# A change to a kernel

A Trainium2 kernel in raw Bass. Each change is traced through the code before it is run; then its result is given, and at the end why.

## The inputs

From the reference program:

~~~python
D_MODEL = 2048
BATCH = 1
SEQ = 256
DEPTH = 2
N_META = 16
N_A = DEPTH // 2
N_B = DEPTH - N_A
HG_KDIM = 128
HG_HEADS = D_MODEL // HG_KDIM
HG_FDIM = HG_HEADS * HG_KDIM
HG_VDIM = D_MODEL // HG_HEADS
CHUNK = 64
FOX_HEADS = 16
FOX_HDIM = D_MODEL // FOX_HEADS
Q_BLOCK = 128
EPS = 1e-6
MASK_VALUE = -1e30
DEPTH_2 = 1
D_MIX = D_MODEL
CONV_CH = D_MIX // 2
HEAD_DIM = 64
N_Q_HEADS = (D_MIX - CONV_CH) // HEAD_DIM
N_KV_HEADS = 2
GQA_GROUP = N_Q_HEADS // N_KV_HEADS
ATTN_CH = N_Q_HEADS * HEAD_DIM
KV_CH = N_KV_HEADS * HEAD_DIM
IN_COLS = 2 * CONV_CH + ATTN_CH + 2 * KV_CH
CONV_K = 31
WINDOW = 128
BLOCK = 128
ROT_DIM = HEAD_DIM // 4
ROPE_THETA = 500000.0
N_KEYS = 128
N_EXPERTS = N_KEYS * N_KEYS
PEER_HEADS = 8
PEER_KEY_DIM = 256
PEER_HALF = PEER_KEY_DIM // 2
PEER_TOPK = 16
PEER_CHUNK = 128
_drawn_inputs = setup_inputs
def setup_inputs(seed=0):
    out = dict(first_inputs(seed))
    for name, value in second_inputs(seed + 1).items():
        if name != "x":
            out[name + "_2"] = value
    return out
def setup_inputs(seed=0):
    import zlib
    import numpy as np
    out = dict(_drawn_inputs(seed))
    spreads = {}
    factors = {'gamma_lb': 3.989,
     'a_out_norm': 2.921,
     'kv_norm': 5.494,
     'fox_b_f': 3.08,
     'fox_k_norm': 7.097,
     'b_norm': 5.394,
     'b_q_norm': 7.122,
     'norm1_g_2': 9.299,
     'conv_ln_g_2': 28.96,
     'conv_ln_b_2': 30.04,
     'q_norm_g_2': 31.841,
     'k_norm_g_2': 32.836,
     'attn_sinks_2': 57.656,
     'norm2_g_2': 21.488,
     'b_in_2': 8.0,
     'conv_dw_b_2': 8.0}
    for name, (base, spread) in spreads.items():
        noise = np.random.default_rng([zlib.crc32(name.encode()), seed]).standard_normal(out[name].shape)
        drawn = base * np.exp(spread * noise) if base else spread * noise
        out[name] = __import__('jax').numpy.asarray(drawn.astype(out[name].dtype))
    for name, factor in factors.items():
        out[name] = (out[name] * factor).astype(out[name].dtype)
    return out
~~~

## The kernel

This version passes the check below. Parts that the changes do not touch are left out, as marked.

~~~python
from contextlib import ExitStack
import numpy as np
import concourse.bass as bass
from concourse import mybir
ALU = mybir.AluOpType
ACT = mybir.ActivationFunctionType
F32 = mybir.dt.float32
F32R = mybir.dt.float32r
BF16 = mybir.dt.bfloat16
U32 = mybir.dt.uint32
I32 = mybir.dt.int32
AX_X = mybir.AxisListType.X
P = 128
D = 2048
KT = D // P
META = 16
SEQ = 256
L = META + SEQ
# ... lines 19 to 24 left out
CONV_T = 8
TAPS = 31
HD = 64
PEER_HEADS = 8
TOPK = 16
SLOTS = PEER_HEADS * TOPK
GROUPS = SEQ // P
# ... lines 32 to 36 left out
T_BOUT = T_QZ + 2 * HEADS
T_CONV = T_BOUT + KT
T_SWK = T_CONV + 2 * CONV_T
T_SWV = T_SWK + 1
# ... lines 41 to 54 stand in the diff
for _name, _n in (("a_norm", KT), ("gamma0", KT), ("gamma1", KT), ("a_out_norm", HEADS), ("kv_norm", KT),
                  ("k_norm", HEADS), ("b_norm", KT), ("q_norm", HEADS), ("norm1", KT), ("b_in", 26),
# ... lines 57 to 61 left out
CONSTS = {}
# ... lines 63 to 73 left out
def constants():
    c = np.zeros((P, N_CONSTS), np.float32)
    def put(name, a):
        at, n = CONSTS[name]
# ... lines 78 to 84 left out
    for base in (0, HD):
# ... lines 86 to 118 left out
def static(v):
    return isinstance(v, int)
def need(eng, sem, value):
    if not static(value) or value > 0:
        eng.wait_ge(sem, value)
def within(i, n):
    return not static(i) or 0 <= i < n
class Chain:
    def __init__(self, eng, sem):
        self.eng, self.sem, self.base, self.n = eng, sem, 0, 0
    def link(self, ins):
        ins.then_inc(self.sem, 1)
        self.n += 1
        self.eng.wait_ge(self.sem, self.base + self.n)
    def run(self, body, full, count, tail):
        for i in range(full + 1):
            before = self.n
            body(i)
        per = self.n - before
        total = self.base + self.n
        with self.eng.Fori(full + 1, count) as i:
            self.base, self.n = total + (i - (full + 1)) * per, 0
            body(i)
            assert self.n == per
        self.base, self.n = total + (count - full - 1) * per, 0
        for i in range(count, count + tail):
            body(i)
# ... lines 146 to 154 stand in the diff
        t = Tile.__new__(Tile)
        t.k = T_CONV if static(self.n) and self.n == T_PEERQ - 1 else self.k + 1
        t.q = (self.q + 1) % 4
        t.m = self.m + (self.q == 3)
        t.n = self.n + 1
        return t
def build(nc, hT_in, params_in, consts_in, masks_in, pos_in, keys_in, w_in, u_in, v_in, out):
    with ExitStack() as ctx:
        def sem(name):
            return ctx.enter_context(nc.semaphore(name))
        def tensor(stack, name, shape, dt=F32, **kw):
            return stack.enter_context(nc.sbuf_tensor(name, shape, dt, **kw))
        params = tensor(ctx, "params", [P, N_PARAMS])
        consts = tensor(ctx, "consts", [P, N_CONSTS])
        rinv = tensor(ctx, "rinv", [P, L])
# ... lines 170 to 186 left out
        xb = (tensor(ctx, "xb_hi", [P, KT, L], F32R), tensor(ctx, "xb_lo", [P, KT, L], F32R))
# ... lines 188 to 191 left out
        bank = [ctx.enter_context(nc.psum_tensor(f"bank{i}", [P, 512], F32)) for i in range(8)]
# ... lines 193 to 196 left out
                tensor(st, "g_" + name, [P, L]) for name in ("qr", "fr", "vr", "zr", "qs", "fg", "kk", "zs", "sq_q",
                                                             "sq_f", "sq_z", "logf", "cum", "dmid", "dlast", "e_mid",
                                                             "e_nmid", "e_cum", "e_last", "qi", "ki", "qe", "ks",
                                                             "osq", "lnv", "rn", "on", "mm"))
# ... lines 201 to 261 left out
        e.iota = tensor(ctx, "e_iota", [P, SUBKEYS], BF16)
        SPREAD_BYTES = STEP * (SUBKEYS + 4 * SEG)
# ... lines 264 to 271 left out
        with ExitStack() as st:
            st.enter_context(nc.sbuf_tensor("e_skip", [P, SPREAD_BYTES + 2 * SEQ], F32))
# ... lines 274 to 280 stand in the diff
            r.keys = tensor(st, "r_keys", [P, 2 * PEER_HEADS, P])
            r.qT = tensor(st, "r_qT", [P, SEQ])
# ... lines 283 to 296 stand in the diff
            at = PARAMS[name][0]
            return params[0:rows, bass.ds(at + j, n)]
        def con(name, rows=P):
            at, n = CONSTS[name]
            return consts[0:rows, at:at + n]
        token_at = {nc.scalar: 0, nc.vector: 0, nc.gpsimd: 0}
        def lone(eng):
            token_at[eng] = (token_at[eng] + 1) % 8
            k = 8 * list(token_at).index(eng) + token_at[eng]
            if eng is nc.scalar:
                eng.activation(token[:, k:k + 1], con("one"), ACT.Copy)
            elif eng is nc.vector:
                eng.memset(token[:, k:k + 1], 0.0)
            else:
                eng.tensor_tensor(token[:, k:k + 1], con("one"), con("one"), ALU.add)
        def at3(t, j, cols=slice(None)):
            return t[:, bass.ds(j, 1), cols]
        def one3(ap):
            return ap.rearrange("p (a n) -> p a n", a=1)
# ... lines 316 to 318 left out
        w_lo_done = [sem("w_lo_done0"), sem("w_lo_done1")]
        halves_done = sem("halves_done")
        evacuated = sem("evacuated")
# ... lines 322 to 335 left out
        def split_hi(act, t):
            act.wait_ge(w_loaded[t.q], 16 * t.m + 16)
            for half in range(2):
                need(act, halves_done, 2 * t.n + half - 3 if not static(t.n) or t.n not in RESUMED else 2 * T_CONV)
                act.activation(whi[:, (2 * t.q + half) % 4, :], raw[:, t.q, half * 1024:(half + 1) * 1024],
                               ACT.Copy).then_inc(w_hi_done, 1)
        def split_lo(eng, t, half):
            eng.wait_ge(w_hi_done, 2 * t.k + half + 1)
# ... lines 344 to 353 stand in the diff
                    te.wait_ge(x_split, SPLITS[t.n] - (8 if half == 0 else 0))
                slot = (2 * t.q + half) % 4
                for k in range(8):
                    kk = half * 8 + k
                    hi, lo = whi[:, slot, k * P:(k + 1) * P], wlo[:, slot, k * P:(k + 1) * P]
                    te.matmul(ps, hi, x[0][:, kk, cols], start=(kk == 0), stop=False)
                    te.matmul(ps, hi, x[1][:, kk, cols], start=False, stop=False)
                    last = te.matmul(ps, lo, x[0][:, kk, cols], start=False, stop=(kk == KT - 1))
                last.then_inc(halves_done, 1)
        RESUMED = (T_PEERQ, T_PEERQ + 1)
        def project_fp32(te, t, x, n):
            te.wait_ge(evacuated, t.n - 1)
            te.wait_ge(w_loaded[t.q], 16 * t.m + 16)
            ps = bank[t.q % 2][:, 0:n]
# ... lines 368 to 372 left out
        def landed(eng, t):
            eng.wait_ge(halves_done, 2 * t.n + 2)
        def proj_ps(t, n):
            return bank[t.q % 2][:, 0:n]
# ... lines 377 to 385 left out
        def out_tensor(te, ch, spec):
            base, x, cols, _, _, _ = spec
            n = cols.stop - cols.start
            if base == T_WOUT:
                te.wait_ge(S.cm, CONV_T)
                te.wait_ge(S.m, NQ)
            def body(i):
                for s in range(4):
                    if base == T_WOUT:
                        project_fp32(te, Tile(base, i, s), x, n)
                    else:
                        project(te, Tile(base, i, s), x, slice(0, n))
# ... lines 398 to 400 left out
            te.matmul(SUM[:, 0:n], con("ones"), root[:, 0:n], start=True, stop=True).then_inc(sum_done, 1)
# ... lines 402 to 408 left out
        def out_scalar(act, ch, spec):
            base, _, cols, gain, y, _ = spec
            n = cols.stop - cols.start
            def body(i):
                for s in range(4):
# ... lines 414 to 416 left out
                    if within(j - 1, KT):
                        act.wait_ge(evacuated, t.n)
# ... lines 419 to 437 left out
        def out_vector(ve, ch, spec, halves):
            base, _, cols, gain, y, nroot = spec
            n = cols.stop - cols.start
            def body(i):
                for s in range(4):
                    j, t = out_steps(base, i, s)
                    if within(j - 1, KT):
                        ve.wait_ge(halves_done, 2 * t.n)
                        ve.tensor_tensor(at3(hT, j - 1, cols), one3(bank[(t.q + 3) % 4 % 2][:, 0:n]),
                                         at3(hT, j - 1, cols), ALU.add).then_inc(evacuated, 1)
# ... lines 448 to 473 left out
            def body(i):
                for s in range(4):
                    if splits_next(base, 4 * i + s):
                        for half in halves:
                            split_lo(po, Tile(base, i, s).next(), half)
# ... lines 479 to 484 left out
        masks_f, masks_c, masks_r = sem("masks_f"), sem("masks_c"), sem("masks_r")
# ... lines 486 to 506 left out
        B_VT, B_KT, B_AT, B_DS, B_O = bank[3], bank[4], bank[5], bank[6], bank[7]
# ... lines 508 to 515 left out
        def hgrn_tensor(te, ch):
# ... lines 517 to 524 left out
            def body(h):
# ... lines 526 to 553 left out
                if within(p, HEADS):
# ... lines 555 to 560 left out
                    for chs in ((0, 1, 3), (2, 4)):
                        for c_ in chs:
                            cs, rows, n = span(c_)
                            if c_ < NCH:
                                ds = te.matmul(B_DS[:, c_ * P:(c_ + 1) * P], g.kst[rows, n, :], g.v[rows, n, :],
# ... lines 566 to 737 left out
            def body(h):
                for s in range(4):
                    split_lo(po, Tile(T_HGRN, h, s).next(), 1)
# ... lines 741 to 748 left out
            def body(i):
                for u in range(2):
                    h = 2 * i + u
                    if within(h, HEADS):
                        project(te, Tile(T_KV, i, 2 * u), xa, cols_all)
                        project(te, Tile(T_KV, i, 2 * u + 1), xa, cols_all)
                        te.wait_ge(ksq_done, h + 1)
                        need(te, krn_done, h)
                        if static(h) and h == 0:
                            te.wait_ge(root_done, 2)
                        te.matmul(SUM[:, 0:L], con("ones"), f.ksq[:], start=True, stop=True).then_inc(ksum_done, 1)
# ... lines 760 to 835 left out
            def body(i):
                for s in range(4):
                    split_lo(po, Tile(T_KV, i, s).next(), 1)
# ... lines 839 to 1014 left out
            def body(i):
                for s in range(4):
                    t = Tile(T_CONV, i, s)
                    if static(t.n) and t.n == T_CONV:
                        te.wait_ge(xn1_done, KT)
                    project_fp32(te, t, xn1, SEQ)
            ch.run(body, 0, CONV_T // 2, 0)
        def conv_scalar(act, ch):
            def body(i):
                for u in range(2):
                    j = 2 * i + u
                    if within(j - 1, CONV_T):
                        act.wait_ge(evacuated, Tile(T_CONV, i, 2 * u).n)
                        need(act, hconv_done, j - 1)
                        act.activation(c.sg[:], c.gr[:], ACT.Sigmoid, bias=par("b_in", CONV_T + j - 1))\
                            .then_inc(csig_done, 1)
                    if within(j - 1, CONV_T):
                        side_products(act, j)
# ... lines 1033 to 1100 left out
            def body(i):
                for s in range(4):
                    if s % 2 and within(2 * i + s // 2 - 1, CONV_T):
                        side_sum(po, 2 * i + s // 2)
            ch.run(body, 1, CONV_T // 2, 0)
        NQ = 8
        NSLOT = 2 + NQ
        S = Named()
# ... lines 1109 to 1263 left out
        def swa_vector(ve, ch):
            for s in range(NSLOT + 6):
# ... lines 1266 to 1292 left out
                if s == 2:
                    landed(ve, Tile(T_SWV, 0, 0))
                    ve.tensor_tensor(c.vr[:], proj_ps(Tile(T_SWV, 0, 0), SEQ), rinv[:, 0:SEQ], ALU.mult)\
                        .then_inc(evacuated, 1)
# ... lines 1297 to 1301 left out
                if 0 <= j < NQ:
# ... lines 1303 to 1305 left out
                    ve.tensor_tensor(c.qr[:], proj_ps(tq, SEQ), rinv[:, 0:SEQ], ALU.mult).then_inc(evacuated, 1)
# ... lines 1307 to 1336 left out
                if 0 <= j < NQ:
                    ve.wait_ge(S.o, j + 1)
                    ve.tensor_copy(xn2[:, CONV_T + j, :], B_RO[:, SEQ:2 * SEQ]).then_inc(S.m, 1)
# ... lines 1340 to 1359 left out
                if 0 <= j < NQ:
                    ve.wait_ge(S.ex, j + 1)
# ... lines 1362 to 1368 left out
                if s - 1 in CONV_SLOTS:
                    k = CONV_SLOTS.index(s - 1)
                    ve.wait_ge(S.csig, k + 1)
                    ve.tensor_tensor(xn2[:, k, :], c.cys[k % 2], c.csig[:], ALU.mult).then_inc(S.cm, 1)
        def rotary(ve, ch, src, dst, done):
            ve.tensor_tensor(dst[:], src[:], c.cos[:], ALU.mult)
            ch.link(ve.tensor_tensor(c.t1[:], B_RO[:, 0:SEQ], c.sin[:], ALU.mult))
            ve.tensor_tensor(dst[:], dst[:], c.t1[:], ALU.add).then_inc(done, 1)
        S.q_f_k = sem("s_k_f")
        c.csqs = [c.csq[:], c.acc[:]]
        c.cys = [c.cy[:], c.sg[:]]
        S.soft, S.csig = sem("s_soft"), sem("s_csig")
        def swa_pool(po, ch):
            for s in range(NSLOT):
                if s == 0:
                    side_sum(po, CONV_T)
        R = Named()
# ... lines 1386 to 1465 stand in the diff
                .then_inc(R.soft, 1)
            ve.wait_ge(R.soft, 2)
            ch.link(ve.tensor_reduce(r.st[:, 0, :], g4, AX_X, ALU.add))
            ch.link(ve.reciprocal(r.st[:, 1, :], r.st[:, 0, :]))
# ... lines 1470 to 1500 stand in the diff
        spread, spread_in = sem("spread"), sem("spread_in")
        gelu_done, coef_done = sem("gelu_done"), sem("coef_done")
        coef_hi_done, coef_split = sem("coef_hi_done"), sem("coef_split")
        flushed, stored = sem("flushed"), sem("stored")
        STEPS = SEQ // STEP
        def slots_tensor(te, ch):
            te.wait_ge(R.soft, 3)
            te.wait_ge(R.top, 16)
# ... lines 1509 to 1513 left out
        def slots_scalar(act, ch):
            act.wait_ge(slots_tr, 1)
            for w in range(2):
                act.activation(e.slots[:, w, :, :],
                               bank[3][:, w * SEQ:(w + 1) * SEQ].rearrange("p (a b) -> p a b", b=1)
                               .broadcast_to([P, SEQ, 2]), ACT.Copy)
# ... lines 1520 to 1527 stand in the diff
            half = j % 2 if j < AHEAD else 0
            return bank[up_bank(j)][:, half * SEQ:(half + 1) * SEQ]
        UP_FIRST = (3, 0)
# ... lines 1531 to 1538 left out
        def spread_step(te, g_, q):
            b, at = q % 2, q + g_ * STEPS
            te.wait_ge(cols_set, at + 1)
            need(te, spread_in, at - 1)
            if g_ and q < 2:
                te.wait_ge(flushed, 8 * (g_ - 1) + FLUSHED_AT[3 + b] + 1)
            for k in range(STEP):
                ps = S_BANKS[b][:, k * SEG:(k + 1) * SEG]
                for w in range(3):
                    last = te.matmul(ps, e.row[:, b, k, :], e.col[:, b, w, k, :], start=(w == 0), stop=(w == 2))
            last.then_inc(spread, 1)
        def up_project(te, t, ps):
            for half in range(2):
                te.wait_ge(w_lo_done[half], t.k + 1)
# ... lines 1553 to 1560 left out
        def up_tensor(te, ch, g_):
            for j in range(16):
                if j == UP_FIRST[0] and g_ == 0:
                    slots_tensor(te, ch)
                t = Tile(T_U[g_], j // 4, j % 4)
                if j >= AHEAD:
# ... lines 1567 to 1589 stand in the diff
                if j == UP_FIRST[0] and g_ == 0:
                    slots_scalar(act, ch)
# ... lines 1592 to 1597 left out
                for k in late_of(g_, j):
                    gelu(act, g_, k, k % 2)
# ... lines 1600 to 1620 stand in the diff
                             ALU.is_equal)
            ve.wait_ge(one_set, at + 1)
# ... lines 1623 to 1628 left out
        def keys(at, n):
            return e.iota[:, at:at + n].rearrange("p (t n b) -> p t n b", t=1, b=2).broadcast_to([P, STEP, n // 2, 2])
        def per_token(ap, n):
            return ap.rearrange("p t (n b) -> p t n b", n=1).broadcast_to([P, STEP, n // 2, 2])
        def gate_parts(ve, ch):
# ... lines 1634 to 1640 stand in the diff
            ch.link(ve.tensor_tensor(e.rest[:, 1, :], e.rest[:, 0, :], e.gates[:, 1, :, 0], ALU.subtract))
            ch.link(ve.tensor_copy(e.gates[:, 2, :, :], twice(e.rest[:, 1, :])))
        def both_lo(ve, t):
            for half in range(2):
# ... lines 1645 to 1662 stand in the diff
                flush(ve, g_ - 1)
            for j in range(16):
                steps, late = steps_of(g_, j), late_of(g_, j)
                for q in steps[:2]:
                    if q >= 2 or g_ == 0:
                        operands(ve, g_, q)
                if g_ or j >= UP_FIRST[0]:
# ... lines 1670 to 1675 stand in the diff
                    hidden(ve, g_, k)
                    if n:
                        gated(ve, g_, k - 1)
                if late:
                    gated(ve, g_, late[-1])
            def body(i):
# ... lines 1682 to 1700 stand in the diff
            te.wait_ge(evacuated, T_V[g_] - g_ * SEG)
# ... lines 1702 to 1704 left out
            def body(i):
                for s in range(4):
# ... lines 1707 to 1709 left out
                    for half in range(2):
                        te.wait_ge(w_lo_done[half], t.k + 1)
                        slot = (2 * t.q + half) % 4
                        for k in range(8):
                            kk = half * 8 + k
                            ps = bank[kk // 2][:, kk % 2 * SEQ:(kk % 2 + 1) * SEQ]
# ... lines 1716 to 1721 left out
            ch.run(body, 0, SEG // 4 - 1, 1)
# ... lines 1723 to 1729 stand in the diff
                    j, t = 4 * i + s, Tile(T_V[g_], i, s)
                    if within_all(t.next(), i):
                        split_hi(act, t.next())
                    if within(j + 1, SEG):
                        act.wait_ge(halves_done, 2 * t.n)
                        lone(act)
                        coef_hi(j + 1, (s + 1) % 2)
# ... lines 1737 to 1743 left out
            def body(i):
                for s in range(4):
                    j, t = 4 * i + s, Tile(T_V[g_], i, s)
                    if within_all(t.next(), i):
                        both_lo(ve, t.next())
                    if within(j + 1, SEG):
                        coef_lo(j + 1, (s + 1) % 2)
            ch.run(body, 0, SEG // 4 - 1, 1)
        def flush(ve, g_):
            ve.wait_ge(halves_done, 2 * (T_V[g_] + SEG))
            for b in FLUSHED_AT:
                h2 = hT[:, 2 * b:2 * b + 2, cols_q]
                need(ve, flushed, 8 * g_)
                ve.tensor_tensor(h2, bank[b][:].rearrange("p (a b) -> p a b", a=2), h2, ALU.add).then_inc(flushed, 1)
        IN_ALL = 16 * 7
        @block.sync
        def _(sp):
# ... lines 1761 to 1769 left out
            def split(n):
                for half in range(2):
                    sp.wait_ge(w_lo_done[half], n - 3)
            def used(n):
                sp.wait_ge(halves_done, 2 * n - 6)
            def split_late(n):
                for half in range(2):
                    sp.wait_ge(w_lo_done[half], n - 3 - NATIVE)
# ... lines 1778 to 1795 left out
            weights(T_CONV + 4, T_PEERQ + 4, w_tile, used)
# ... lines 1797 to 1803 stand in the diff
                sp.dma_start(out[:, 2 * b:2 * b + 2, :], hT[:, 2 * b:2 * b + 2, cols_q]).then_inc(stored, 16)
            sp.wait_ge(stored, 16 * 8)
        @block.tensor
        def _(te):
# ... lines 1808 to 1817 left out
            te.wait_ge(masks_r, 16)
# ... lines 1819 to 1823 left out
        def _(act):
# ... lines 1825 to 1832 left out
            act.dma_start(c.mask[:], masks_in[:, TAB_H + MASK_F:]).then_inc(masks_c, 16)
# ... lines 1834 to 1841 stand in the diff
                down_scalar(act, ch, g_)
# ... lines 1843 to 1862 left out
        def _(po):
# ... lines 1864 to 1870 left out
            swa_pool(po, ch)
# ... lines 1872 to 1879 stand in the diff
    a = {k: np.asarray(v) for k, v in inputs.items()}
    def cols(v):
        return v.reshape(-1, P).T
    def tiles(w):
        n = w.shape[1] // P
        return w.reshape(KT, P, n, P).transpose(2, 1, 0, 3).reshape(n, P, D)
# ... lines 1886 to 1893 left out
    w2, b2 = a["w_in_2"], a["b_in_2"]
# ... lines 1895 to 1905 stand in the diff
        at, n = PARAMS[name]
# ... lines 1907 to 1927 left out
    cst, msk = constants()
# ... lines 1929 to 1936 stand in the diff
    args = [nc.dram_tensor("in_" + k, v.shape, mybir.dt.from_np(v.dtype), kind="ExternalInput").ap()
# ... lines 1938 to 1942 left out
~~~

## The check

Each version is built for the chip and then run in the instruction-level simulator with its race detector on. The run must end, and the outputs must be finite and agree with the reference within bounds. A version can fail by a data race, a semaphore race, a deadlock, NaN or inf, wrong values, a read of memory that it has not written, or a refusal by the build. The simulator fills memory that was never written with NaN and refuses most reads of bytes that still belong to an earlier tile.

## Change 1, to the kernel above

~~~diff
--- before.py
+++ after.py
@@ -41,14 +41,18 @@
 T_SWQ = T_SWV + 1
 T_WOUT = T_SWQ + 8
 T_PEERQ = T_WOUT + KT
-TILES = T_PEERQ + 2 * PEER_HEADS
+EARLY = 32
+TILES = T_PEERQ + 2 * PEER_HEADS + EARLY
 NATIVE = T_PEERQ - T_CONV
 SUBKEYS = 128
 SEGS = 2
 SEG = SUBKEYS // SEGS
-T_U = [TILES + 2 * SEG * n for n in range(SEGS)]
-T_V = [t + SEG for t in T_U]
-TILES_ALL = TILES + 2 * SUBKEYS
+N_UP = (SEG - EARLY, SEG)
+UP_AT = (EARLY, 0)
+UP_BEFORE = (0, SEG - EARLY)
+T_U = [TILES, TILES + N_UP[0] + SEG]
+T_V = [T_U[g] + N_UP[g] for g in range(SEGS)]
+TILES_ALL = T_V[1] + SEG
 STEP = 8
 PARAMS = {}
 _at = 0
@@ -146,9 +150,9 @@
 class Named:
     pass
 class Tile:
-    def __init__(self, base, i, s):
+    def __init__(self, base, i, s, turn=4):
         self.q = (base + s) % 4
-        self.m = i + (base + s) // 4
+        self.m = i * (turn // 4) + (base + s) // 4
         self.n = 4 * self.m + self.q
         self.k = self.n - (NATIVE if base >= T_PEERQ else 0)
     def next(self):
@@ -274,7 +278,7 @@
             e.coef = tensor(st, "e_coef", [P, SEG, SEQ])
         r = Named()
         with ExitStack() as st:
-            st.enter_context(nc.sbuf_tensor("r_skip", [P, SPREAD_BYTES + 2 * SEQ], F32))
+            st.enter_context(nc.sbuf_tensor("r_skip", [P, SPREAD_BYTES + 2 * SEQ + EARLY * SEQ], F32))
             e.e1 = tensor(st, "e_e1", [P, GROUPS, SLOTS])
             e.e2 = tensor(st, "e_e2", [P, GROUPS, SLOTS])
             e.gate = tensor(st, "e_gate", [P, GROUPS, SLOTS])
@@ -283,14 +287,13 @@
             r.work = tensor(st, "r_work", [P, GROUPS, SEQ])
             r.top = tensor(st, "r_top", [P, GROUPS, 2, TOPK])
             r.topi = tensor(st, "r_topi", [P, GROUPS, 2, TOPK], U32)
-            r.topf = tensor(st, "r_topf", [P, GROUPS, 2, TOPK])
+            r.topf = tensor(st, "r_topf", [P, GROUPS, 2, TOPK], BF16)
             r.cand = tensor(st, "r_cand", [P, GROUPS, TOPK * TOPK])
             r.val = tensor(st, "r_val", [P, GROUPS, TOPK])
             r.ci = tensor(st, "r_ci", [P, GROUPS, TOPK], U32)
             r.cij = tensor(st, "r_cij", [P, 2, GROUPS, TOPK], U32)
-            r.cf = tensor(st, "r_cf", [P, 2, GROUPS, TOPK])
-            r.oh = tensor(st, "r_oh", [P, GROUPS, TOPK, TOPK])
-            r.ex = tensor(st, "r_ex", [P, 2, GROUPS, TOPK])
+            r.cf = tensor(st, "r_cf", [P, 2, GROUPS * TOPK, 2], BF16)
+            r.oh = tensor(st, "r_oh", [P, GROUPS * TOPK, TOPK], BF16)
             r.st = tensor(st, "r_st", [P, 2, GROUPS * PEER_HEADS])
             r.vals = tensor(st, "r_vals", [P, GROUPS, SLOTS])
         def par(name, j=0, n=1, rows=P):
@@ -344,10 +347,10 @@
             slot = (2 * t.q + half) % 4
             eng.tensor_tensor(wlo[:, slot, :], raw[:, t.q, half * 1024:(half + 1) * 1024],
                               whi[:, slot, :].bitcast(F32), ALU.subtract).then_inc(w_lo_done[half], 1)
-        def project(te, t, x, cols, skipped=0):
+        def project(te, t, x, cols, skipped=0, ps=None):
             n = cols.stop - cols.start
             need(te, evacuated, t.n - 1 - skipped)
-            ps = bank[t.q % 2][:, 0:n]
+            ps = bank[t.q % 2][:, 0:n] if ps is None else ps
             for half in range(2):
                 te.wait_ge(w_lo_done[half], t.k + 1)
                 if static(t.n) and t.n in FIRST:
@@ -1386,80 +1389,131 @@
         (R.sub, R.top, R.soft) = (
             sem("r_" + name) for name in ("sub", "top", "soft"))
         B_SUB = (bank[3], bank[4])
+        R_BANKS = (0, 1, 5, 6)
+        HEAD = 6
+        TURN = 2 * HEAD
+        KEY_AT, UP_KEPT = (0, 2), {1: 0, 3: 1, 4: 2, 5: 3}
+        kept = sem("kept")
+        def route_tile(i, s):
+            return Tile(T_PEERQ, i, s, TURN)
+        def route_ps(q):
+            return bank[R_BANKS[q]][:, 0:SEQ]
+        def head_of(i, s):
+            return 2 * i + s // HEAD
         def route_tensor(te, ch):
             te.wait_ge(rinv_done, 3)
-            def body(i):
-                for s in range(4):
-                    j, t = 4 * i + s, Tile(T_PEERQ, i, s)
-                    if within(j, 16):
-                        project(te, t, xb, slice(0, SEQ))
-                    if within(j - 1, 16):
+            te.wait_ge(evacuated, T_PEERQ)
+            def body(i):
+                for s in range(TURN):
+                    t, p = route_tile(i, s), s % HEAD
+                    project(te, t, xb, slice(0, SEQ), skipped=2, ps=route_ps(t.q))
+                    if p - 1 in KEY_AT:
+                        w = KEY_AT.index(p - 1)
+                        j = 2 * head_of(i, s) + w
                         te.wait_ge(evacuated, t.n)
-                        need(te, R.top, j - 2)
+                        need(te, R.top, j - 1)
                         for n in range(2):
-                            last = te.matmul(one3(B_SUB[(s - 1) % 2][:, n * P:(n + 1) * P]),
-                                             r.qT[:, n * P:(n + 1) * P], at3(r.keys, j - 1), start=True, stop=True)
+                            last = te.matmul(one3(B_SUB[w][:, n * P:(n + 1) * P]),
+                                             r.qT[:, n * P:(n + 1) * P], at3(r.keys, j), start=True, stop=True)
                         last.then_inc(R.sub, 1)
-                    if static(j) and j == 16:
-                        break
-            ch.run(body, 1, 4, 1)
+            ch.run(body, 0, 4, 0)
+        def keep(act, t, h, p):
+            u = 4 * h + UP_KEPT[p]
+            act.wait_ge(evacuated, t.n + 1)
+            lone(act)
+            act.activation(at3(e.coef, u), one3(e.hid[:, UP_KEPT[p] % 2, :]), ACT.Gelu).then_inc(kept, 1)
         def route_scalar(act, ch):
             def body(i):
-                for s in range(4):
-                    split_hi(act, Tile(T_PEERQ, i, s).next())
-            ch.run(body, 0, 4, 0)
+                for s in range(TURN):
+                    split_hi(act, route_tile(i, s).next())
+                    if s and (s - 1) % HEAD in UP_KEPT:
+                        keep(act, route_tile(i, s - 1), head_of(i, s - 1), (s - 1) % HEAD)
+                    if s == 0 and (not static(i) or i):
+                        keep(act, route_tile(i - 1, TURN - 1), head_of(i - 1, TURN - 1), HEAD - 1)
+            ch.run(body, 1, 4, 0)
             for j in range(UP_FIRST[0]):
                 split_hi(act, Tile(T_U[0], j // 4, j % 4).next())
+                if j == 0:
+                    keep(act, Tile(T_U[0] - 1, 0, 0), PEER_HEADS - 1, HEAD - 1)
             act.wait_ge(R.soft, 1)
             act.activation(e.gate[:], e.gate[:], ACT.Exp).then_inc(R.soft, 1)
         def route_vector(ve, ch):
-            def head(h):
+            def candidates():
                 for n in range(GROUPS):
                     cand3 = r.cand[:, n, :].rearrange("p (a b) -> p a b", a=TOPK)
                     last = ve.tensor_tensor(
                         cand3, r.top[:, n, 0, :].rearrange("p (a b) -> p a b", b=1).broadcast_to([P, TOPK, TOPK]),
                         r.top[:, n, 1, :].rearrange("p (a b) -> p a b", a=1).broadcast_to([P, TOPK, TOPK]), ALU.add)
                 ch.link(last)
-                top16(ve, ch, lambda n: r.cand[:, n, :], lambda n: r.val[:, n, :], lambda n: r.ci[:, n, :])
+                top8(ve, ch, lambda n: r.cand[:, n, :], lambda n: r.val[:, n, :], lambda n: r.ci[:, n, :])
+            def positions():
+                next8(ve, ch, SEQ, lambda n: r.val[:, n, :], lambda n: r.ci[:, n, :])
                 ve.tensor_single_scalar(r.cij[:, 0, :, :], r.ci[:], 4, op=ALU.logical_shift_right)
                 ve.tensor_single_scalar(r.cij[:, 1, :, :], r.ci[:], 15, op=ALU.bitwise_and)
                 ch.link(ve.tensor_copy(r.topf[:], r.topi[:]))
-                ch.link(ve.tensor_copy(r.cf[:], r.cij[:]))
-                iota = con("iota")[:, 0:TOPK].rearrange("p (a b) -> p a b", a=1).broadcast_to([P, TOPK, TOPK])
-                for w in range(2):
-                    for n in range(GROUPS):
-                        last = ve.tensor_tensor(
-                            r.oh[:, n, :, :],
-                            r.cf[:, w, n, :].rearrange("p (a b) -> p a b", b=1).broadcast_to([P, TOPK, TOPK]),
-                            iota, ALU.is_equal)
-                    ch.link(last)
-                    for n in range(GROUPS):
-                        last = ve.tensor_tensor(
-                            r.oh[:, n, :, :], r.oh[:, n, :, :],
-                            r.topf[:, n, w, :].rearrange("p (a b) -> p a b", a=1).broadcast_to([P, TOPK, TOPK]),
-                            ALU.mult)
-                    ch.link(last)
-                    ch.link(ve.tensor_reduce(r.ex[:, w, :, :], r.oh[:], AX_X, ALU.add))
-                for w, dst in enumerate((e.e1, e.e2)):
-                    ve.tensor_copy(dst[:, :, bass.ds(h * TOPK, TOPK)], r.ex[:, w, :, :])
-                ch.link(ve.tensor_copy(r.vals[:, :, bass.ds(h * TOPK, TOPK)], r.val[:]))
-            def body(i):
-                for s in range(4):
-                    j, t = 4 * i + s, Tile(T_PEERQ, i, s)
-                    if within(j, 16):
-                        landed(ve, t)
-                        need(ve, R.sub, j)
-                        ve.tensor_tensor(r.qT[:], proj_ps(t, SEQ), rinv[:, 0:SEQ], ALU.mult).then_inc(evacuated, 1)
-                    if within(j - 1, 16):
-                        ve.wait_ge(R.sub, j)
-                        w = (s - 1) % 2
-                        top16(ve, ch, lambda n: B_SUB[w][:, n * P:(n + 1) * P], lambda n: r.top[:, n, w, :],
-                              lambda n: r.topi[:, n, w, :], j - 1)
-                        if w == 1:
-                            head((j - 2) // 2 if static(j) else 2 * i + (s - 2) // 2)
-                    if static(j) and j == 16:
-                        break
-            ch.run(body, 1, 4, 1)
+                ch.link(ve.tensor_copy(r.cf[:].rearrange("p w a b -> p (w a) b"),
+                                       r.cij[:].rearrange("p w g (a b) -> p (w g a) b", b=1)
+                                       .broadcast_to([P, 2 * GROUPS * TOPK, 2])))
+            def gather(h, w):
+                oh4 = r.oh[:].rearrange("p (g a) b -> p g a b", g=GROUPS)
+                ch.link(ve.tensor_tensor(
+                    r.oh[:].rearrange("p a (n b) -> p a n b", b=2),
+                    r.cf[:, w, :, :].rearrange("p a (n b) -> p a n b", n=1)
+                    .broadcast_to([P, GROUPS * TOPK, TOPK // 2, 2]),
+                    e.iota[:, 0:TOPK].rearrange("p (a n b) -> p a n b", a=1, b=2)
+                    .broadcast_to([P, GROUPS * TOPK, TOPK // 2, 2]), ALU.is_equal))
+                ch.link(ve.tensor_tensor(
+                    oh4, oh4, r.topf[:, :, w, :].rearrange("p g (a b) -> p g a b", a=1)
+                    .broadcast_to([P, GROUPS, TOPK, TOPK]), ALU.mult))
+                dst = (e.e1, e.e2)[w]
+                ch.link(ve.tensor_reduce(dst[:, :, bass.ds(h * TOPK, TOPK)], oh4, AX_X, ALU.add))
+                if w:
+                    ch.link(ve.tensor_copy(r.vals[:, :, bass.ds(h * TOPK, TOPK)], r.val[:]))
+            def evacuate(t, h, p):
+                landed(ve, t)
+                if p in KEY_AT:
+                    need(ve, R.sub, 2 * h + KEY_AT.index(p))
+                    dst = r.qT[:]
+                else:
+                    need(ve, kept, 4 * h + UP_KEPT[p] - 1)
+                    dst = e.hid[:, UP_KEPT[p] % 2, :]
+                ve.tensor_tensor(dst, route_ps(t.q), rinv[:, 0:SEQ], ALU.mult).then_inc(evacuated, 1)
+            def sub_top(h, w):
+                j = 2 * h + w
+                ve.wait_ge(R.sub, j + 1)
+                top16(ve, ch, lambda n: B_SUB[w][:, n * P:(n + 1) * P], lambda n: r.top[:, n, w, :],
+                      lambda n: r.topi[:, n, w, :], j)
+            def body(i):
+                for s in range(TURN):
+                    t, h, p = route_tile(i, s), head_of(i, s), s % HEAD
+                    later = not static(i) or i or s >= HEAD
+                    split_lo(ve, t.next(), 0)
+                    if s:
+                        evacuate(route_tile(i, s - 1), head_of(i, s - 1), (s - 1) % HEAD)
+                    elif later:
+                        evacuate(route_tile(i - 1, TURN - 1), head_of(i - 1, TURN - 1), HEAD - 1)
+                    if p == 0 and later:
+                        positions()
+                    if p == 1 and later:
+                        gather(h - 1, 0)
+                    if p == 2:
+                        sub_top(h, 0)
+                    if p == 3 and later:
+                        gather(h - 1, 1)
+                    if p == 4:
+                        sub_top(h, 1)
+                    if p == 5:
+                        candidates()
+            ve.tensor_copy(e.iota[:], con("iota"))
+            ve.wait_ge(w_lo_done[0], T_CONV + 1)
+            ch.run(body, 1, 4, 0)
+            split_lo(ve, Tile(T_U[0], 0, 0).next(), 0)
+            evacuate(Tile(T_U[0] - 1, 0, 0), PEER_HEADS - 1, HEAD - 1)
+            positions()
+            split_lo(ve, Tile(T_U[0], 0, 1).next(), 0)
+            gather(PEER_HEADS - 1, 0)
+            split_lo(ve, Tile(T_U[0], 0, 2).next(), 0)
+            gather(PEER_HEADS - 1, 1)
             v4 = r.vals[:].rearrange("p g (h k) -> p (g h) k", k=TOPK)
             g4 = e.gate[:].rearrange("p g (h k) -> p (g h) k", k=TOPK)
             ve.tensor_tensor(g4, v4, v4[:, :, 0:1].broadcast_to([P, GROUPS * PEER_HEADS, TOPK]), ALU.subtract)\
@@ -1470,31 +1524,33 @@
             rs = r.st[:, 1, :].rearrange("p (a b) -> p a b", b=1)
             ve.tensor_tensor(g4, g4, rs.broadcast_to([P, GROUPS * PEER_HEADS, TOPK]), ALU.mult).then_inc(R.soft, 1)
             ve.wait_ge(R.soft, 3)
-        def top16(ve, ch, src, val, idx, tile=None):
+        def turns(ve, op):
+            lone(ve)
+            for n in range(GROUPS):
+                last = op(n)
+            return last
+        def top8(ve, ch, src, val, idx, tile=None):
             work = r.work[:, :, 0:src(0).shape[1]]
-            ns = range(GROUPS)
-            def turns(op):
-                lone(ve)
-                for n in ns:
-                    last = op(n)
-                return last
-            ch.link(turns(lambda n: ve.max(val(n)[:, 0:8], src(n))))
-            turns(lambda n: ve.max_index(idx(n)[:, 0:8], val(n)[:, 0:8], src(n)))
-            for n in ns:
+            ch.link(turns(ve, lambda n: ve.max(val(n)[:, 0:8], src(n))))
+            turns(ve, lambda n: ve.max_index(idx(n)[:, 0:8], val(n)[:, 0:8], src(n)))
+            for n in range(GROUPS):
                 last = ve.match_replace(work[:, n, :], val(n)[:, 0:8], src(n), -3.0e38)
             if tile is None:
                 ch.link(last)
             else:
                 last.then_inc(R.top, 1)
                 ve.wait_ge(R.top, tile + 1)
-            ch.link(turns(lambda n: ve.max(val(n)[:, 8:16], work[:, n, :])))
-            ch.link(turns(lambda n: ve.max_index(idx(n)[:, 8:16], val(n)[:, 8:16], work[:, n, :])))
+        def next8(ve, ch, width, val, idx):
+            work = r.work[:, :, 0:width]
+            ch.link(turns(ve, lambda n: ve.max(val(n)[:, 8:16], work[:, n, :])))
+            ch.link(turns(ve, lambda n: ve.max_index(idx(n)[:, 8:16], val(n)[:, 8:16], work[:, n, :])))
+        def top16(ve, ch, src, val, idx, tile):
+            top8(ve, ch, src, val, idx, tile)
+            next8(ve, ch, src(0).shape[1], val, idx)
         def route_pool(po, ch):
-            po.wait_ge(w_lo_done[0], T_CONV + 1)
-            def body(i):
-                for s in range(4):
-                    for half in range(2):
-                        split_lo(po, Tile(T_PEERQ, i, s).next(), half)
+            def body(i):
+                for s in range(TURN):
+                    split_lo(po, route_tile(i, s).next(), 1)
             ch.run(body, 0, 4, 0)
         slots_tr, slots_in = sem("slots_tr"), sem("slots_in")
         one_set, cols_set = sem("one_set"), sem("cols_set")
@@ -1520,8 +1576,8 @@
             act.activation(e.slot_gate, bank[4][:, 0:SEQ], ACT.Copy).then_inc(slots_in, 1)
         AHEAD = 12
         S_BANKS = (bank[3], bank[4])
-        UP_BANKS = (2, 5, 6, 7, 0, 1)
-        FLUSHED_AT = {b: n for n, b in enumerate((2, 3, 4, 5, 6, 7, 0, 1))}
+        UP_BANKS = (2, 7, 5, 6, 0, 1)
+        FLUSHED_AT = {b: n for n, b in enumerate((2, 3, 4, 7, 5, 6, 0, 1))}
         def up_bank(j):
             return UP_BANKS[j // 2] if j < AHEAD else UP_BANKS[j % 4]
         def up_ps(j):
@@ -1567,23 +1623,36 @@
                     te.wait_ge(evacuated, T_U[g_] - g_ * SEG + 2 * (j - AHEAD + 1))
                 elif g_:
                     te.wait_ge(flushed, 8 * (g_ - 1) + FLUSHED_AT[up_bank(j)] + 1)
-                elif up_bank(j) < 2:
+                elif up_bank(j) in R_BANKS:
                     te.wait_ge(evacuated, T_U[0])
                 up_project(te, t, up_ps(j))
                 for q in steps_of(g_, j):
                     spread_step(te, g_, q)
-            with te.Fori(4, SEG // 4) as i:
+            with te.Fori(4, N_UP[g_] // 4) as i:
                 for s in range(4):
                     t = Tile(T_U[g_], i, s)
                     te.wait_ge(evacuated, t.n - g_ * SEG - 3)
                     up_project(te, t, up_ps(AHEAD + s))
+        multiplied = sem("multiplied")
         def spread_in_of(act, g_, q):
-            act.wait_ge(spread, q + g_ * STEPS + 1)
-            act.activation(e.coef[:, :, q * STEP:(q + 1) * STEP],
-                           S_BANKS[q % 2][:].rearrange("p (c e) -> p e c", c=STEP), ACT.Copy).then_inc(spread_in, 1)
+            first = EARLY if g_ == 0 else 0
+            if g_ == 0:
+                act.wait_ge(multiplied, q + 1)
+            else:
+                act.wait_ge(spread, q + g_ * STEPS + 1)
+            act.activation(e.coef[:, first:SEG, q * STEP:(q + 1) * STEP],
+                           S_BANKS[q % 2][:].rearrange("p (c e) -> p e c", c=STEP)[:, first:SEG, :], ACT.Copy)\
+                .then_inc(spread_in, 1)
+        def multiply_kept(ve, q):
+            ve.wait_ge(spread, q + 1)
+            if q == 0:
+                ve.wait_ge(kept, EARLY)
+            now = e.coef[:, 0:EARLY, q * STEP:(q + 1) * STEP]
+            ve.tensor_tensor(now, S_BANKS[q % 2][:].rearrange("p (c e) -> p e c", c=STEP)[:, 0:EARLY, :], now,
+                             ALU.mult).then_inc(multiplied, 1)
         def gelu(act, g_, j, b):
             act.wait_ge(evacuated, T_U[g_] - g_ * SEG + j + 1)
-            need(act, coef_done, j - 1 + g_ * SEG)
+            need(act, coef_done, j - 1 + UP_BEFORE[g_])
             act.activation(e.act[:, b, :], e.hid[:, b, :], ACT.Gelu).then_inc(gelu_done, 1)
         def up_scalar(act, ch, g_):
             for j in range(16):
@@ -1600,21 +1669,24 @@
             def body(i):
                 for s in range(4):
                     j, t = 4 * i + s, Tile(T_U[g_], i, s)
-                    if within(j, SEG):
+                    if within(j, N_UP[g_]):
                         split_hi(act, t.next())
                     act.wait_ge(evacuated, t.n - g_ * SEG)
-                    need(act, coef_done, j - 2 + g_ * SEG)
+                    need(act, coef_done, j - 2 + UP_BEFORE[g_])
                     act.activation(e.act[:, (s + 1) % 2, :], e.hid[:, (s + 1) % 2, :], ACT.Gelu)\
                         .then_inc(gelu_done, 1)
-                    if static(j) and j == SEG:
+                    if static(j) and j == N_UP[g_]:
                         break
-            with act.Fori(4, SEG // 4) as i:
+            with act.Fori(4, N_UP[g_] // 4) as i:
                 body(i)
-            body(SEG // 4)
+            body(N_UP[g_] // 4)
         def operands(ve, g_, q):
             b, at = q % 2, q + g_ * STEPS
             now = slice(q * STEP, (q + 1) * STEP)
-            need(ve, spread, at - 1)
+            if g_ == 0 and q >= 2:
+                multiply_kept(ve, q - 2)
+            else:
+                need(ve, spread, at - 1)
             ve.tensor_tensor(pairs(e.one[:, b, :, :]), keys(g_ * SEG, SEG), per_token(e.slots[:, 1, now, :], SEG),
                              ALU.is_equal).then_inc(one_set, 1)
             ve.tensor_tensor(pairs(e.row[:, b, :, :]), keys(0, SUBKEYS), per_token(e.slots[:, 0, now, :], SUBKEYS),
@@ -1634,7 +1706,6 @@
             ve.wait_ge(slots_in, 1)
             def twice(ap):
                 return ap.rearrange("p (a b) -> p a b", b=1).broadcast_to([P, SEQ, 2])
-            ve.tensor_copy(e.iota[:], con("iota"))
             ch.link(ve.tensor_copy(e.gates[:, 0, :, :], twice(e.slot_gate)))
             ch.link(ve.tensor_tensor(e.rest[:, 0, :], e.slot_gate, e.gates[:, 0, :, 0], ALU.subtract))
             ch.link(ve.tensor_copy(e.gates[:, 1, :, :], twice(e.rest[:, 0, :])))
@@ -1645,18 +1716,18 @@
                 split_lo(ve, t, half)
         def hidden(ve, g_, j):
             ve.wait_ge(halves_done, 2 * (T_U[g_] + (j | 1 if j < AHEAD else j) + 1))
-            need(ve, gelu_done, j - 1 + g_ * SEG)
+            need(ve, gelu_done, j - 1 + UP_BEFORE[g_])
             ve.tensor_tensor(e.hid[:, j % 2, :], up_ps(j), rinv[:, 0:SEQ],
                              ALU.mult).then_inc(evacuated, 1)
         def gated(ve, g_, j):
-            ve.wait_ge(gelu_done, j + 1 + g_ * SEG)
-            ve.tensor_tensor(at3(e.coef, j), one3(e.act[:, j % 2, :]), at3(e.coef, j), ALU.mult)\
+            ve.wait_ge(gelu_done, j + 1 + UP_BEFORE[g_])
+            k = UP_AT[g_] + j
+            ve.tensor_tensor(at3(e.coef, k), one3(e.act[:, j % 2, :]), at3(e.coef, k), ALU.mult)\
                 .then_inc(coef_done, 1)
         def up_vector(ve, ch, g_):
             if g_ == 0:
                 gate_parts(ve, ch)
-                for half in range(2):
-                    ve.wait_ge(w_lo_done[half], T_U[0] + UP_FIRST[0] + 1 - NATIVE)
+                ve.wait_ge(w_lo_done[1], T_U[0] + UP_FIRST[0] + 1 - NATIVE)
             else:
                 for q in steps_of(g_, 0)[:2]:
                     operands(ve, g_, q)
@@ -1670,6 +1741,9 @@
                     both_lo(ve, Tile(T_U[g_], j // 4, j % 4).next())
                 for q in steps[2:]:
                     operands(ve, g_, q)
+                if g_ == 0 and late and late[0] == 0:
+                    multiply_kept(ve, STEPS - 2)
+                    multiply_kept(ve, STEPS - 1)
                 for n, k in enumerate(late):
                     if n == 0:
                         ve.wait_ge(spread_in, STEPS * (g_ + 1))
@@ -1682,19 +1756,20 @@
                 for s in range(4):
                     j, t = 4 * i + s, Tile(T_U[g_], i, s)
                     ve.wait_ge(halves_done, 2 * t.n)
-                    need(ve, gelu_done, j - 2 + g_ * SEG)
+                    need(ve, gelu_done, j - 2 + UP_BEFORE[g_])
                     ve.tensor_tensor(e.hid[:, (s + 1) % 2, :], up_ps(AHEAD + (s + 3) % 4), rinv[:, 0:SEQ],
                                      ALU.mult).then_inc(evacuated, 1)
-                    if within(j, SEG):
+                    if within(j, N_UP[g_]):
                         both_lo(ve, t.next())
-                    ve.wait_ge(gelu_done, j + g_ * SEG)
-                    ve.tensor_tensor(at3(e.coef, j - 1), one3(e.act[:, (s + 1) % 2, :]), at3(e.coef, j - 1),
+                    ve.wait_ge(gelu_done, j + UP_BEFORE[g_])
+                    k = UP_AT[g_] + j - 1
+                    ve.tensor_tensor(at3(e.coef, k), one3(e.act[:, (s + 1) % 2, :]), at3(e.coef, k),
                                      ALU.mult).then_inc(coef_done, 1)
-                    if static(j) and j == SEG:
+                    if static(j) and j == N_UP[g_]:
                         break
-            with ve.Fori(4, SEG // 4) as i:
+            with ve.Fori(4, N_UP[g_] // 4) as i:
                 body(i)
-            body(SEG // 4)
+            body(N_UP[g_] // 4)
         def within_all(t, i):
             return not static(i) or t.n < TILES_ALL
         def down_tensor(te, ch, g_):
@@ -1723,7 +1798,7 @@
         def down_scalar(act, ch, g_):
             def coef_hi(j, b):
                 act.activation(one3(e.coef_hi[:, b, :]), at3(e.coef, j), ACT.Copy).then_inc(coef_hi_done, 1)
-            act.wait_ge(coef_done, SEG * (g_ + 1))
+            act.wait_ge(coef_done, UP_BEFORE[g_] + N_UP[g_])
             coef_hi(0, 0)
             def body(i):
                 for s in range(4):
@@ -1797,7 +1872,7 @@
             weights(T_PEERQ + 4, TILES, w_tile, split_late)
             for g_ in range(SEGS):
                 weights(T_U[g_], T_V[g_],
-                        lambda n: u_in[bass.ds(n - T_U[g_] + g_ * SEG, 1)].rearrange("a p c -> p a c"), split_late)
+                        lambda n: u_in[bass.ds(n - T_U[g_] + UP_BEFORE[g_], 1)].rearrange("a p c -> p a c"), split_late)
                 weights(T_V[g_], T_V[g_] + SEG, lambda n: v_in[:, bass.ds(n - T_V[g_] + g_ * SEG, 1), :], split_late)
             for n, b in enumerate(FLUSHED_AT):
                 sp.wait_ge(flushed, 8 * (SEGS - 1) + n + 1)
@@ -1834,8 +1909,10 @@
             act.dma_start(c.posi[:], pos_in.partition_broadcast(P)).then_inc(masks_c, 16)
             conv_scalar(act, ch)
             swa_scalar(act, ch)
+            act.wait_ge(S.m, NQ)
+            act.wait_ge(S.cm, CONV_T)
+            act.dma_start(r.keys[:], keys_in).then_inc(masks_r, 16)
             out_scalar(act, ch, OUT[2])
-            act.dma_start(r.keys[:], keys_in).then_inc(masks_r, 16)
             route_scalar(act, ch)
             for g_ in range(SEGS):
                 up_scalar(act, ch, g_)
@@ -1872,8 +1949,7 @@
             out_pool(po, ch, OUT[2], (0, 1))
             route_pool(po, ch)
             for j in range(UP_FIRST[0]):
-                for half in range(2):
-                    split_lo(po, Tile(T_U[0], j // 4, j % 4).next(), half)
+                split_lo(po, Tile(T_U[0], j // 4, j % 4).next(), 1)
 def kernel(**inputs):
     import concourse.bacc as bacc
     from concourse.bass_utils import run_bass_kernel_spmd
@@ -1895,11 +1971,15 @@
     C = CONV_T * P
     q_w, q_b = w2[:, 2 * C:3 * C][:, qmap], b2[2 * C:3 * C][qmap]
     wo2 = np.concatenate([a["w_out_2"][:C], a["w_out_2"][C:][qmap]], 0)
+    u = a["peer_u_2"].reshape(SUBKEYS, SUBKEYS, KT, P).transpose(1, 3, 2, 0).reshape(SUBKEYS, P, D)
+    pq = tiles(a["peer_w_q_2"])
+    first = [x for h in range(PEER_HEADS)
+             for x in (pq[2 * h], u[4 * h], pq[2 * h + 1], u[4 * h + 1], u[4 * h + 2], u[4 * h + 3])]
     w_all = np.concatenate([
         interleave(w_a[:16], w_a[16:32], w_a[32:48], w_a[48:]), tiles(a["a_w_out"][0]),
         interleave(kvt[:16], kvt[16:]), tiles(forget), interleave(bt[:16], bt[16:]), tiles(a["b_w_out"][0]),
         interleave(tiles(w2[:, :C]), tiles(w2[:, C:2 * C])), tiles(w2[:, 3 * C:]), tiles(q_w), tiles(wo2),
-        tiles(a["peer_w_q_2"])])
+        np.stack(first)])
     assert w_all.shape[0] == TILES
     pk = np.zeros((P, N_PARAMS), np.float32)
     def put(name, v):
@@ -1929,8 +2009,7 @@
     arrays = {
         "hT": h0, "params": pk, "consts": cst, "masks": msk, "pos": a["positions_2"].reshape(SEQ),
         "keys": a["peer_sub_keys_2"].transpose(3, 0, 1, 2).reshape(P, 2 * PEER_HEADS, P),
-        "w": w_all, "u": a["peer_u_2"].reshape(SUBKEYS, SUBKEYS, KT, P).transpose(1, 3, 2, 0)
-        .reshape(SUBKEYS, P, D), "v": a["peer_v_2"].reshape(SUBKEYS, SUBKEYS, D),
+        "w": w_all, "u": u[EARLY:], "v": a["peer_v_2"].reshape(SUBKEYS, SUBKEYS, D),
     }
     arrays = {k: np.ascontiguousarray(v) for k, v in arrays.items()}
     nc = bacc.Bacc("TRN2", target_bir_lowering=False, num_devices=1)
~~~

### Trace

1. Inventory, in diff order.
- Constants: EARLY=32, N_UP=(32,64), UP_AT=(32,0), UP_BEFORE=(0,32), with new T_U and T_V.
- `Tile` gains `turn`.
- `r_skip` grows by EARLY*SEQ words; `r.topf`, `r.cf` and `r.oh` become BF16; `r.ex` goes.
- `project` takes `ps`.
- Routing becomes turns of 12 tiles on banks 0, 1, 5, 6, with semaphore `kept`; half 0 of the low split moves to Vector.
- top16 is cut into top8 and next8.
- UP_BANKS and FLUSHED_AT are reordered.
- `multiplied` and `multiply_kept` are new.
- Counts for gelu, coef and hidden are rebased; the `e.iota` write moves earlier.
- The keys DMA moves before `out_scalar`.
- Host packing of `w` and `u` changes.

2. Tile numbering. TILES = T_PEERQ+48. `route_tile(i,s)` has m = 3i+(base+s)//4, so n = T_PEERQ+12i+s; i=0..3 covers 48 tiles. The host list per head is pq, u, pq, u, u, u. KEY_AT=(0,2) and UP_KEPT={1:0,3:1,4:2,5:3} match it. T_V[0]=T_U[0]+32, T_U[1]=T_U[0]+96, T_V[1]=T_U[1]+64. `u_in` holds u[32:]: g=0 reads 0..31 (keys 32..63), g=1 reads 32..95 (keys 64..127). All 128 keys are covered once.

3. Does the kept gelu overlap routing buffers? SPREAD_BYTES = 8*(128+256) = 3072, so `e_skip` is 3584 words = 14336 B and `e.coef` follows directly. Rows 0..31 end at 14336+32768 = 47104 B. `r_skip` is (3584+8192)*4 = 47104 B. The routing tensors sit only over rows 32..63 or later, and Scalar fills `first:SEG` = 32..63 only in the spread phase, after `slots_in`. Disjoint.

4. Projection banks. `skipped=2` gives evacuated >= t.n-3, so tile n-4, the last user of bank R_BANKS[q], is out. Entry waits T_PEERQ. In the up phase, tiles 0..3 of g=0 use banks 2 and 7, outside R_BANKS. Tiles 4..11 use 5, 6, 0, 1 and wait evacuated T_U[0]. For j=12..15 the waits of 2, 4, 6, 8 new evacuations free banks 2, 7, 5, 6. For g=1 the flush order (2,3,4,7,5,6,0,1) is indexed by bank, and the sync loop enumerates the same dict. Whether bank 7 has an older reader rests on left-out attention lines; those finish before S.m reaches 8, which Tensor waits for in `out_tensor`.

5. `e.hid` and `kept`. For u=0,1 the wait is vacuous; for u=2 Vector waits kept>=1; for u=31, kept>=30, so u-2 has been read. Scalar's `keep` waits evacuated t.n+1. Does `hidden(0,0)` or `(0,1)` overwrite a slot still being read? `multiply_kept(0)` waits kept>=32 on Vector earlier. Covered.

6. Key products. For j=0 Tensor waits evacuated t.n at p=1, then multiplies. Vector evacuates p=2 only with R.sub >= 2h+1, and the next p=0 with 2h+2. Tensor reuses bank 3 or 4 with R.top >= j-1, so item j-2 has left PSUM; next8 searches `r.work`, not PSUM. At h=7, R.top ends at 16, matching `slots_tensor`.

7. Interleaved head work. Candidates run at p=5; positions at the following p=0, before `sub_top` at p=2 overwrites `r.topi` and `r.work`. `topf` is already copied. gather(0) at p=1 and gather(1) at p=3 use `topf` and `cf`; `r.val` is copied at p=3 before the next candidates at p=5. The tail performs head 7. Each result is linked before use. Integers below 128 are exact in BF16, and the one-hot sum has one nonzero term.

8. Views. `cf` is [P,2,32,2]; `w g a` order matches `cij`. The slice [P,32,2] becomes [P,32,1,2], broadcast to [P,32,8,2]; iota 0:16 becomes [P,1,8,2]. Each has three free dims. `e.iota` is written on Vector before the run and chain waits separate it from the first gather, at s=7. Its name is in the outer scope.

9. Chain counts. Vector runs with full=1: body(0) lacks head -1, body(1) is complete, and the Fori bodies for i=2,3 match it. The assertion holds. Tensor uses no links. Scalar static bodies 0 and 1, then two looped.

10. Low-split semaphores. Pool leaves w_lo_done[0] at T_CONV+1 after tile T_PEERQ; Vector waits exactly that, then adds half 0 alone. After routing it splits T_U[0]+1, +2, +3. Pool adds half 1 for the same tiles. Vector waits w_lo_done[1] >= T_U[0]+4-NATIVE before `both_lo` starts at T_U[0]+4. No two engines increment unordered. Pool's removed wait was on half 0, which Pool no longer increments.

11. Is there a cycle in routing? At step s Scalar splits n+1, needing tile n-1 multiplied, then waits for evacuation of n-1. Vector splits n+1, evacuates n-1. Tensor on n needs splits from step s-1 only. R.sub for p=2 was issued after tile p=1. At the end, Scalar's split of T_U[0]+3 needs tile T_U[0]+1, whose low half Vector issues before positions. It advances.

12. Spread with the kept product. Operands q=2 calls multiply_kept(0), waiting spread>=1, the same bound as the removed need. Scalar waits multiplied q+1, so the two reads of bank 3 or 4 are ordered, and Tensor rewrites after spread_in q-1. Multiplies for q=30,31 precede the wait spread_in>=32. Does Scalar wait in iteration j on a multiply in Vector's j+1? Those are the first two steps there, ahead of `both_lo(j+2)`; Vector's earlier need is a high split the old flow already required before the spread copies. The exact lists in steps_of are left out.

13. Rebased counts. g=0 ends with coef_done and gelu_done at 32; g=1 starts at UP_BEFORE=32 and ends at 96. `down_scalar` waits 32, then 96. Loop range 4..7 for g=0, then body(8) at j=32 evacuates row 63 and breaks. UP_AT puts j=0 at row 32. The evacuated base T_U[1]-64 = T_U[0]+32 is correct.

14. Keys DMA. It writes bytes 50176..58368 of the overlay after S.m>=8 and S.cm>=8, while `out_scalar` and the WOUT matmuls still run. Would it hit `xn2`? The placement of `xn2` is left out. The Vector tail of attention is covered by those counts. The Tensor consumer still waits masks_r>=16. Nothing printed shows an overlap.

15. Weighing. The counters, banks and index maps agree on first, middle and last trips. The riskiest access is the early `r.keys` DMA, closed against attention buffers by the S.m and S.cm waits, with the `xn2` address unseen. The riskiest ordering is multiply against spread copy, closed by `act.wait_ge(multiplied, q + 1)`. The forecast is a pass, with residual doubt for an overlay race.

Verdict before the run: it passes the check (chance of passing: 80 in 100).

### Result

The version deadlocked.

~~~text
DeadlockException: Deadlock detected!
simulate(): machine quiescent with 11 timeline(s) still parked — deadlock:
  Core 0: DVE waits for ACT, ACT waits for DVE.
  The program has branches, so an instruction said to be still to come may never run.
  Core 0: DVE is stuck at I-17435 (TensorTensor, kernel.py:348): w_hi_done (Sem105) is 442 and must be >= 443. ACT I-13130 (Activation, kernel.py:343) would add 1, but comes 3 instructions after I-13125, where ACT is stuck; 103 more instructions would add to it.
  Core 0: ACT is stuck at I-13125 (Activation, kernel.py:1643): multiplied (Sem228) is 30 and must be >= 31. DVE I-17439 (TensorTensor, kernel.py:1651) would add 1, but comes 2 instructions after I-17435, where DVE is stuck; 1 more instruction would add to it.
  Core 0: SP is stuck at I-291 (EventSemaphore, just before kernel.py:1857): w_lo_done0 (Sem106) is 221 and must be >= 222. DVE I-17435 (TensorTensor, kernel.py:348) would add 1, but DVE is stuck at it; 51 more 
~~~

## Trying a fix

Scalar (ACT) is parked in `spread_in_of` at `multiplied` 30, needing 31: q = 30. Vector (DVE) is parked in `split_lo` at `w_hi_done` 442, needing 443 = 2*221 + 1. Tile 221 is likely `T_U[0]` + 12, split at j = 11. Vector's multiply comes two instructions later, after both halves of `both_lo`; Scalar's high split comes three after its copy. Each waits for the other. At earlier j the multiplies left from the previous step ride in `operands` for `steps[:2]`, ahead of `both_lo`. The change put the last two, `multiply_kept(ve, STEPS - 2)` and `STEPS - 1`, behind it. Step 12's check against `both_lo` covered only the riding ones. A repair can issue both before that split; Vector's order alone then needs altering. The message is cut within SP's line.

~~~diff
--- before.py
+++ after.py
@@ -1738,11 +1738,11 @@
                     if q >= 2 or g_ == 0:
                         operands(ve, g_, q)
+                if g_ == 0 and late and late[0] == 0:
+                    multiply_kept(ve, STEPS - 2)
+                    multiply_kept(ve, STEPS - 1)
                 if g_ or j >= UP_FIRST[0]:
                     both_lo(ve, Tile(T_U[g_], j // 4, j % 4).next())
                 for q in steps[2:]:
                     operands(ve, g_, q)
-                if g_ == 0 and late and late[0] == 0:
-                    multiply_kept(ve, STEPS - 2)
-                    multiply_kept(ve, STEPS - 1)
                 for n, k in enumerate(late):
                     if n == 0:
~~~

With `multiplied` raised to 32 before `both_lo`, Scalar can copy q = 30 and 31 and reach its split. The multiplies need `spread` 31 and 32; their operands were already issued, since 30 multiplies had passed, and Tensor's step 31 needs only `spread_in` 30. No count changes, and `spread_in` 32 is still awaited before `hidden`. The remaining risk is a later fault in the shortened loop or the second segment, which this run never reached. Chance of passing: 86 in 100.

The patched version passed the check.

The run confirms that issuing both multiplies before `both_lo` ends the deadlock; the patched version was not run on a chip. The patch cures the fault and gives up only the low split's place ahead of the last two multiplies. "needs only `spread_in` 30" is false: `spread_step` also has `te.wait_ge(cols_set, at + 1)`. That earlier multiplies ride in `operands` for `steps[:2]` rests on the left-out `steps_of`, and that Scalar copies q = 31 before its high split rests on left-out lines of `up_scalar`.

## Why change 1 failed

Before the change, Scalar's spread copy waited only for `spread`, which Tensor raises. `act.wait_ge(multiplied, q + 1)` is the new edge. Both engines wait in program order, so an increment may not stand behind a wait for work that its waiter issues only after waiting for that increment.

The kernel would hang on a chip too: the Trainium skill's page on debugging hangs lists an unsatisfiable set of semaphore waits as a cause of hangs.

The trace in hindsight. Step 12 went wrong. It asked the right question, whether Scalar waits on a multiply in Vector's next trip, and then closed it with "Those are the first two steps there, ahead of `both_lo(j+2)`". That can hold only for the multiplies inside `operands` for `steps[:2]`. Reading the `up_vector` hunk downwards would have shown where the last two stand, although `steps_of` is left out.

Its further remark, that Vector's earlier need is a high split required before the spread copies, does not hold at the deadlock: the message puts that split, ACT I-13130, after the copy at I-13125.

Step 15 took the new wait as enough for the riskiest ordering and forecast a pass. The wait does order the two PSUM reads, but it is also half of the deadlock. Step 11 searched for a cycle only in routing.

To carry over. When a change makes one engine wait for a new semaphore raised by another, list the waits that precede each increment in the raising engine's printed order, especially for the last trips handled outside the regular call. Check that none of them needs work the first engine issues after its new wait.
